# A change to a kernel

A Trainium2 kernel in Tile. Each change is traced through the code before it is run; then its result is given, and at the end why.

## The inputs

From the reference program:

~~~python
D_MODEL = 1024
BATCH = 1
SEQ = 256
DEPTH = 2
GRID_W = 64
NA_HEADS = 8
NA_HEAD_DIM = 64
NA_WIDTH = NA_HEADS * NA_HEAD_DIM
NA_ROWS = 8
NA_COLS = 16
Q_BLOCK_COLS = 16
KEY_BAND_COLS = Q_BLOCK_COLS + NA_COLS
N_COL_BLOCKS = GRID_W // Q_BLOCK_COLS
F_GROUPS = 4
F_GROUP_DIM = 128
F_WIDTH = F_GROUPS * F_GROUP_DIM
IN_COLS = 3 * NA_WIDTH + F_WIDTH + 2 * D_MODEL
D_FF = 2816
RMS_EPS = 1e-6
D_MIX = D_MODEL
N_MIXERS = 4
D_GROUP = D_MIX // N_MIXERS
MLA_HEADS = 4
MLA_Q_RANK = D_MODEL // 4
MLA_KV_RANK = D_MODEL // 8
MLA_NOPE = 64
MLA_ROPE = 32
MLA_V = D_GROUP // MLA_HEADS
ROPE_THETA = 10000.0
CONV_WIDTH = 3
CONV_CH = D_GROUP
POOL_WINDOWS = (2, 4, 8, 16)
POOL_GROUPS = len(POOL_WINDOWS)
POOL_CH = D_GROUP // POOL_GROUPS
SWA_HEADS = 4
SWA_KV_HEADS = 2
SWA_HEAD_DIM = D_GROUP // SWA_HEADS
SWA_WINDOW = 128
BLOCK = 128
D_FF_2 = -(-8 * D_MODEL // (3 * 256)) * 256
D_IN = sum(IN_SPLITS)
_drawn_inputs = setup_inputs
def setup_inputs(seed=0):
    out = dict(first_inputs(seed))
    for name, value in second_inputs(seed + 1).items():
        if name != "x":
            out[name + "_2"] = value
    return out
def setup_inputs(seed=0):
    import zlib
    import numpy as np
    out = dict(_drawn_inputs(seed))
    spreads = {}
    factors = {}
    for name, (base, spread) in spreads.items():
        noise = np.random.default_rng([zlib.crc32(name.encode()), seed]).standard_normal(out[name].shape)
        drawn = base * np.exp(spread * noise) if base else spread * noise
        out[name] = __import__('jax').numpy.asarray(drawn.astype(out[name].dtype))
    for name, factor in factors.items():
        out[name] = (out[name] * factor).astype(out[name].dtype)
    return out
~~~

## The kernel

This version passes the check below. Parts that the changes do not touch are left out, as marked.

~~~python
from collections import defaultdict, deque
from contextlib import ExitStack
import concourse.bass as bass
import concourse.tile as tile
from concourse import mybir
from concourse._compat import with_exitstack
F32 = mybir.dt.float32
F32R = mybir.dt.float32r
AF = mybir.ActivationFunctionType
ALU = mybir.AluOpType
PSUM = bass.MemoryType.PSUM
T = 256
D = 1024
KD = 8
DFF = 2816
KF = DFF // 128
EPS = 1e-6
NEG = -1.0e30
RAW_BUFS = 4
# ... lines 20 to 26 stand in the diff
        self.blocks = blocks
        self.off = [0]
        for _, n in blocks:
            self.off.append(self.off[-1] + 128 * n)
        self.n_load = 0
        self.raw = {}
        self.hi = {}
        self.lo = {}
        self.dest = {}
        self.jobs = []
        self.rank = []
        r = 0
        for b, (kind, n) in enumerate(blocks):
            self.rank.append(r if kind == "w" else None)
            if kind == "w":
                r += 1
            half = n // 2 // 2 * 2
            self.jobs.append((b, 0, half, False))
            self.jobs.append((b, half, n, True))
# ... lines 46 to 49 left out
        self.next = 0
# ... lines 51 to 54 left out
            t = self.pool.tile([128, BLOCK], F32, tag="raw", name="raw", bufs=RAW_BUFS)
# ... lines 56 to 89 left out
        hi, _ = self._tiles(b)
        self.nc.scalar.activation(out=hi[:, s:e], in_=self.raw[b][:, s:e], func=AF.Copy)
        self.n_hi += 1
    def _low(self):
        b, s, e, last = self.jobs[self.n_lo]
        hi, lo = self._tiles(b)
        self.nc.vector.tensor_tensor(
            out=lo[:, s:e], in0=self.raw[b][:, s:e], in1=hi[:, s:e].bitcast(F32), op=ALU.subtract
# ... lines 98 to 103 left out
    def pump(self, pieces=1, upto=None):
# ... lines 105 to 110 left out
        if pieces and self._behind():
            pieces += 1
        for _ in range(pieces):
# ... lines 114 to 119 left out
    def get(self):
        b = self.next
        self.next += 1
        self.pump(upto=b)
        n = self.blocks[b][1]
        return self.hi.pop(b)[:, 0:n], self.lo.pop(b)[:, 0:n]
    def skip(self, b):
        self.pump(upto=b)
        self.next = b + 1
    def retire(self):
        self.retired += 1
class Model:
    def __init__(self, ctx, tc, a, out, blocks, phases):
        self.tc = tc
        nc = self.nc = tc.nc
        self.a = a
        self.out = out
        self.phases = phases
        self.const = ctx.enter_context(tc.tile_pool(name="const", bufs=1))
        self.wp = ctx.enter_context(tc.tile_pool(name="wp", bufs=1))
        self.tp = ctx.enter_context(tc.tile_pool(name="tp", bufs=2))
        self.ps = ctx.enter_context(tc.tile_pool(name="ps", bufs=1, space=PSUM))
        self.w = Weights(nc, self.wp, a["wpack"], blocks)
        self.waiting = deque()
        self.chain = deque()
# ... lines 145 to 155 stand in the diff
            for j, (l, r) in enumerate(((ah, bh), (ah, bl), (al, bh))):
                self.nc.tensor.matmul(
                    out=ps, lhsT=l, rhs=r, start=(i == 0 and j == 0), stop=(i == n - 1 and j == 2)
                )
    def bank(self, tag, bufs):
        if sum(x == tag for x, _ in self.later) >= bufs:
            self.flush()
        return self.ps.tile([128, 512], F32, tag=tag, name=tag, bufs=bufs)
    def b_mm(self):
        return self.bank("mm", 4)
# ... lines 166 to 171 left out
    def tmp(self, tag="tmp", n=T, bufs=4, dt=F32):
        return self.tp.tile([128, n], dt, tag=tag, name=tag, bufs=bufs)
    def tt(self, out, a, b, op=ALU.mult):
        self.nc.vector.tensor_tensor(out=out, in0=a, in1=b, op=op)
    def stt(self, out, a, s, b, op0, op1):
        self.nc.vector.scalar_tensor_tensor(out=out, in0=a, scalar=s, in1=b, op0=op0, op1=op1)
    def act(self, out, in_, func=AF.Copy, **kw):
        self.nc.scalar.activation(out=out, in_=in_, func=func, **kw)
    def split(self, hi, lo, src, tag=None):
        self.act(hi, src)
        self.later.append((tag, lambda: self.tt(lo, src, hi.bitcast(F32), ALU.subtract)))
    def split_scaled(self, hi, lo, src, s, tag=None):
        self.act(hi, src, scale=s)
        self.later.append((tag, lambda: self.stt(lo, src, s, hi.bitcast(F32), ALU.mult, ALU.subtract)))
    def flush(self):
        todo, self.later = self.later, []
        for _, f in todo:
            f()
    def at(self, k, fn):
        self.plan[self.t + k].append(fn)
    def tick(self, fn=None, pieces=1, mode=None):
        mode = mode or self.mode
        self.t += 1
        old, self.later = self.later, []
        if fn is not None:
            self.waiting.append(fn)
        if self.chain:
            self.chain.popleft()()
        if not self.chain:
            while self.waiting:
                self.waiting.popleft()()
        for _, f in old:
            f()
        for f in self.plan.pop(self.t, ()):
            f()
        if mode == "first":
            self.flush()
        self.w.pump(pieces)
        if mode != "next":
            self.flush()
    def drain(self):
        while self.chain:
            self.chain.popleft()()
# ... lines 215 to 217 left out
        while self.plan:
            self.t += 1
            for f in self.plan.pop(self.t, ()):
# ... lines 221 to 223 left out
    def start_norm(self, parts, scale2=None, name="r"):
        nc = self.nc
        st = {}
        m = len(parts)
        def first():
            p = self.b_po()
            for i, (sq, n) in enumerate(parts):
                for t in range(2):
                    for j, s in enumerate(sq):
# ... lines 233 to 238 left out
            if scale2 is None:
                n = parts[0][1]
                if all(q[1] == n for q in parts):
                    nc.vector.tensor_scalar(
                        out=ms, in0=p[:, 0:2 * m], scalar1=1.0 / n, scalar2=EPS, op0=ALU.mult, op1=ALU.add
                    )
                else:
                    for i, (_, n) in enumerate(parts):
                        nc.vector.tensor_scalar(
                            out=ms[:, 2 * i:2 * i + 2], in0=p[:, 2 * i:2 * i + 2], scalar1=1.0 / n, scalar2=EPS,
                            op0=ALU.mult, op1=ALU.add,
                        )
                nc.gpsimd.tensor_tensor(out=col, in0=ms, in1=self.mhalf[:, 0:2 * m], op=ALU.pow)
            else:
                n = parts[0][1]
                nc.vector.tensor_scalar(
                    out=ms, in0=p[:, 0:4], scalar1=1.0 / n, scalar2=None, op0=ALU.mult
                )
                nc.vector.tensor_scalar(
                    out=ms[:, 0:2], in0=ms[:, 0:2], scalar1=EPS, scalar2=None, op0=ALU.add
                )
                nc.gpsimd.tensor_tensor(out=col[:, 0:2], in0=ms[:, 0:2], in1=self.mhalf[:, 0:2], op=ALU.pow)
                self.tt(ms[:, 2:4], ms[:, 2:4], col[:, 0:2])
                self.tt(ms[:, 2:4], ms[:, 2:4], col[:, 0:2])
                nc.vector.tensor_scalar(
                    out=ms[:, 2:4], in0=ms[:, 2:4], scalar1=EPS, scalar2=None, op0=ALU.add
                )
                nc.gpsimd.tensor_tensor(out=col[:, 2:4], in0=ms[:, 2:4], in1=self.mhalf[:, 0:2], op=ALU.pow)
                self.tt(col[:, 2:4], col[:, 2:4], col[:, 0:2])
            st["col"] = col
            self.later.append((None, lambda: st.update(dg=[diag(i) for i in range(m)])))
        def diag(i):
            dg = self.tmp("dg", T, 2)
            for t in range(2):
                at = 2 * i + t
                nc.vector.tensor_scalar(
                    out=dg[:, t * 128:(t + 1) * 128], in0=self.ident, scalar1=st["col"][:, at:at + 1],
                    scalar2=None, op0=ALU.mult,
                )
            return dg
        def second():
# ... lines 280 to 284 left out
            if name in "cg":
                row = self.sp.tile([128, T * m], F32, tag="nrow", name="row")
            else:
                row = self.tmp(name + "row", T * m, 1)
            self.act(row, p[:, 0:T * m])
            st["row"] = [row[:, T * j:T * (j + 1)] for j in range(m)]
        return st, first, second
    def main_norm(self, ss, ss2=None):
# ... lines 293 to 297 left out
        self.chain.append(f)
        self.chain.append(s)
    def half_row(self):
        st = self.r
        def f():
            h = self.fp.tile([128, T], F32, name="rhalf")
            self.act(h, st["row"][0], scale=0.5)
            st["half"] = h
        self.chain.append(f)
    def x_split(self, m, g):
        self.split_scaled(self.xop[:, m, 0:T], self.xop[:, m, T:2 * T], self.x[:, m, :], g[:, m:m + 1])
    def x_square(self, m, g2=None, pool=False):
        x = self.x[:, m, :]
        for tag, gg in (("ss", None), ("ss2", g2))[:1 if g2 is None else 2]:
            kw = {} if gg is None else {"scale": gg[:, m:m + 1]}
            if m == 0:
                acc = self.tmp(tag, T, 1)
                setattr(self, tag, acc)
                self.act(acc, x, AF.Square, **kw)
            else:
                acc = getattr(self, tag)
                sq = self.tmp("sq", T, 3)
                self.act(sq, x, AF.Square, **kw)
                eng = self.nc.gpsimd if pool else self.nc.vector
                self.later.append(
                    (None, lambda acc=acc, sq=sq: eng.tensor_tensor(out=acc, in0=acc, in1=sq, op=ALU.add)))
    def x_ready(self, m, g, g2=None, pool=False):
# ... lines 325 to 327 left out
        if m == KD - 1:
            self.flush()
    def ffn(self, half, g, g2=None):
        nc, w = self.nc, self.w
        r = self.r
        with self.tc.tile_pool(name="ffn", bufs=1) as fp:
            self.fp = fp
            self.mode = "after"
            if half:
                self.half_row()
            hop = fp.tile([128, KF, 2 * T], F32R, name="hop")
            xo = self.xop
            def chunk(m):
                hi, lo = w.get()
                hi = hi.rearrange("p (k c) -> p k c", k=KD)
                lo = lo.rearrange("p (k c) -> p k c", k=KD)
                pg, pu = self.b_mm(), self.b_mm()
# ... lines 345 to 362 stand in the diff
            for m in range(KF):
                chunk(m)
            def outc(m):
                p = self.b_mm()
                for half_k in range(2):
                    hi, lo = w.get()
                    hi = hi.rearrange("p (k c) -> p k c", k=KF // 2)
# ... lines 370 to 386 stand in the diff
            for m in range(KD):
                outc(m)
            self.drain()
    def attn_s(self, st, q, k, keys, bias, sink=None):
        nc = self.nc
        off = [0, keys[0]]
        w = keys[0] + keys[1]
        p = self.b_sc()
        for t in range(2):
            c = slice(t * 128, (t + 1) * 128)
            self.mm(p[:, off[t]:off[t] + keys[t]],
# ... lines 398 to 403 left out
        at = [off[t] + e * t for t in range(2)]
# ... lines 405 to 407 left out
        for t in range(2):
            o = s[:, at[t]:at[t] + keys[t]]
            nc.vector.tensor_tensor_reduce(
                out=o, in0=p[:, off[t]:off[t] + keys[t]], in1=bias[t], scale=1.0,
                scalar=-3.0e38 if sink is None else sink, op0=ALU.add, op1=ALU.max, accum_out=mx[:, t:t + 1],
            )
        nc.vector.tensor_scalar(out=nm, in0=mx, scalar1=-1.0, scalar2=None, op0=ALU.mult)
        for t in range(2):
            o = s[:, at[t]:at[t] + keys[t] + e]
            self.act(o, o, AF.Exp, bias=nm[:, t:t + 1], accum_out=sm[:, t:t + 1])
        st["s"], st["at"], st["keys"], st["sm"] = s, at, keys, sm
    def attn_n(self, st):
        s, at, keys = st["s"], st["at"], st["keys"]
        rc = self.tmp("rc", 2, 4)
        self.nc.vector.reciprocal(out=rc, in_=st["sm"])
        for t in range(2):
            o = s[:, at[t]:at[t] + keys[t]]
            if self.act_scale:
                self.act(o, o, scale=rc[:, t:t + 1])
            else:
                self.nc.vector.tensor_scalar(out=o, in0=o, scalar1=rc[:, t:t + 1], scalar2=None, op0=ALU.mult)
    def attn_t(self, st):
        s, at, keys = st["s"], st["at"], st["keys"]
# ... lines 431 to 433 left out
        for c in range(2):
            for t in range(2):
                if keys[t] > c * 128:
                    self.nc.tensor.transpose(
                        p[:, n:n + 128], s[:, at[t] + c * 128:at[t] + (c + 1) * 128], self.ident
# ... lines 439 to 442 left out
        pl = self.sp.tile([128, n], F32R, tag="pl", name="pl", bufs=self.pbufs)
        self.split(ph, pl, p[:, 0:n], "pt")
        st["p"], st["n"] = (ph, pl), n
    def attn_v(self, st, v, evac):
        po = self.b_po()
        ph, pl = st["p"]
        for c in range(2):
# ... lines 450 to 452 left out
            for j, (l, r) in enumerate(((vh, ph), (vh, pl), (vl, ph))):
# ... lines 454 to 457 left out
        evac(po[:, 0:T])
    def mixer1(self, l, g):
        nc, w = self.nc, self.w
        r = self.r
        xo = self.xop
        with ExitStack() as es:
            mp = es.enter_context(self.tc.tile_pool(name="mix", bufs=1))
            self.sp, self.pbufs, self.act_scale = mp, 3, False
            self.pbufs_s = 2
            self.mode = "first"
            qk = mp.tile([128, 8, 2 * T], F32R, name="qk")
            vh = mp.tile([128, 2, 512], F32R, name="vh")
            vl = mp.tile([128, 2, 512], F32R, name="vl")
            uh = mp.tile([128, 2, 512], F32R, name="uh")
            ul = mp.tile([128, 2, 512], F32R, name="ul")
            yna = mp.tile([128, 4, 2 * T], F32R, name="yna")
            yf = mp.tile([128, 4, 2 * T], F32R, name="yf")
            dh = mp.tile([128, 1280], F32R, tag="dh", name="dh")
            dl = mp.tile([128, 1280], F32R, name="dl")
            tgf = mp.tile([128, KD, T], F32, name="tgf")
            dft = next(b for b in range(w.next, len(w.blocks)) if w.blocks[b][0] == "dft")
            w.dest[dft] = (dh, dl)
            bias = {}
            def load_bias(h):
                bias[h] = mp.tile([128, 512], F32, tag="bias", name="bias", bufs=2)
# ... lines 483 to 485 left out
            def wide(b_hi, k=KD):
                return b_hi.rearrange("p (k c) -> p k c", k=k)
            heads = [dict() for _ in range(8)]
            def step_s(h):
# ... lines 490 to 492 left out
                self.attn_s(heads[h], (q[:, 0:T], q[:, T:]), (k[:, 0:T], k[:, T:]), (T, T),
# ... lines 494 to 496 left out
            def step_v(h):
                c, b = h // 2, 64 * (h % 2)
                def evac(po):
                    self.split(yna[b:b + 64, c, 0:T], yna[b:b + 64, c, T:], po[b:b + 64, :], "po")
                self.attn_v(heads[h], lambda kc: (vh[:, kc, c * 128:(c + 1) * 128], vl[:, kc, c * 128:(c + 1) * 128]), evac)
            def by_token(dst_h, dst_l):
                for b in range(2):
                    hi, lo = w.get()
                    hi, lo = wide(hi), wide(lo)
                    for t in range(2):
# ... lines 507 to 509 left out
                        self.mm(p[:, 0:T], [((xo[:, k, c], xo[:, k, cl]), (hi[:, k, :], lo[:, k, :])) for k in range(KD)])
                        def evac(p=p, t=t, b=b):
                            o = slice(b * 256, (b + 1) * 256)
                            self.split_scaled(dst_h[:, t, o], dst_l[:, t, o], p[:, 0:T], r["col"][:, t:t + 1], "mm")
                        if t:
                            w.retire()
                        self.tick(evac)
            dct = (dh[:, 0:1024].rearrange("p (k c) -> p k c", k=2), dl[:, 0:1024].rearrange("p (k c) -> p k c", k=2))
            pq = {}
            def four_a(j):
# ... lines 520 to 523 left out
                self.mm(p, [((uh[:, t, c], ul[:, t, c]), (dct[0][:, t, :], dct[1][:, t, :])) for t in range(2)])
                ph = mp.tile([128, 512], F32R, tag="ph", name="ph", bufs=3)
                pl = mp.tile([128, 512], F32R, tag="pl", name="pl", bufs=3)
                self.split(ph, pl, p, "sc")
                pq[j] = (ph, pl)
            def four_b(j):
                p = self.b_po()
                ph, pl = pq[j]
                self.mm(p[:, 0:T], [
                    ((dh[:, 1024 + 128 * i:1152 + 128 * i], dl[:, 1024 + 128 * i:1152 + 128 * i]),
                     (ph[:, T * i:T * (i + 1)], pl[:, T * i:T * (i + 1)])) for i in range(2)
                ])
                self.split(yf[:, j, 0:T], yf[:, j, T:], p[:, 0:T], "po")
            def gate(dst, which, m, p, r=r):
                t = self.tmp()
                self.tt(t, p[:, 0:T], r["row"][0])
                self.act(dst, t, AF.Tanh, scale=0.5, bias=self.hbias[:, l, which, m:m + 1])
            def gates(which, blocks, dst):
                for b in blocks:
                    hi, lo = w.get()
                    hi, lo = wide(hi), wide(lo)
                    for i in range(2):
                        c = slice(i * 128, (i + 1) * 128)
                        p = self.b_mm()
                        self.mm(p[:, 0:T], [((hi[:, k, c], lo[:, k, c]), (xo[:, k, 0:T], xo[:, k, T:])) for k in range(KD)])
# ... lines 549 to 551 left out
                        self.tick(lambda p=p, m=m: gate(dst(m), which, m, p))
            def outs(y, blk, evac):
                hi, lo = w.get()
                hi, lo = wide(hi, 4), wide(lo, 4)
                for i in range(4):
                    c = slice(i * 128, (i + 1) * 128)
                    p = self.b_mm()
                    self.mm(p[:, 0:T], [((hi[:, k, c], lo[:, k, c]), (y[:, k, 0:T], y[:, k, T:])) for k in range(4)])
# ... lines 560 to 577 left out
            base = self.t + 1
            for j in range(4):
                self.plan[base + 14 + 2 * j].append(lambda j=j: four_a(j))
                self.plan[base + 16 + 2 * j].append(lambda j=j: four_b(j))
            for h in range(8):
                t0 = base + 6 + 2 * h
                for d, fn in ((0, step_s), (2, lambda h: self.attn_n(heads[h])), (3, lambda h: self.attn_t(heads[h])),
                              (5, step_v)):
                    self.plan[t0 + d].append(lambda fn=fn, h=h: fn(h))
            for b in range(4):
                hi, lo = w.get()
                hi, lo = wide(hi), wide(lo)
                for i in range(2):
                    c = slice(i * 128, (i + 1) * 128)
                    p = self.b_mm()
                    self.mm(p[:, 0:T], [((hi[:, k, c], lo[:, k, c]), (xo[:, k, 0:T], xo[:, k, T:])) for k in range(KD)])
                    def evac(p=p, ch=2 * b + i):
                        t = self.tmp()
                        self.stt(t, p[:, 0:T], 0.125 if ch < 4 else 1.0, r["row"][0], ALU.mult, ALU.mult)
                        self.split(qk[:, ch, 0:T], qk[:, ch, T:], t)
                    if i:
                        w.retire()
                    self.tick(evac)
# ... lines 601 to 611 left out
    def w_o(self, yop, f, g):
        nc, w = self.nc, self.w
        for b in range(2):
            ps = [self.b_mm() for _ in range(4)]
            for h in range(2):
                hi, lo = w.get()
                hi, lo = (v.rearrange("p (k c) -> p k c", k=4) for v in (hi, lo))
                for i in range(4):
                    c = slice(i * 128, (i + 1) * 128)
                    for k in range(4):
                        for j, (l, o) in enumerate(((hi, 0), (hi, T), (lo, 0))):
# ... lines 623 to 626 left out
                    def evac(p=ps[i], m=4 * b + i):
                        x = self.x[:, m, :]
                        self.stt(x, p[:, 0:T], f, x, ALU.mult, ALU.add)
                        self.x_ready(m, g, pool=m < KD - 1)
# ... lines 631 to 633 left out
                    self.tick(evac if h else None, pieces=0 if last else i % 2, mode="first" if last else "next")
    def mixer2(self, l, g):
        nc, w = self.nc, self.w
        r = self.r
        xo = self.xop
        A = l
        with ExitStack() as es:
            mp = es.enter_context(self.tc.tile_pool(name="mix", bufs=1))
            self.sp, self.pbufs, self.act_scale = mp, 2, True
            self.pbufs_s = 3
            self.mode = "first"
            uqw = mp.tile([128, 2048], F32R, tag="u", name="uqw")
            uqw = (uqw[:, 0:1024], uqw[:, 1024:2048])
            ukw = (mp.tile([128, 768], F32R, name="ukh"), mp.tile([128, 768], F32R, name="ukl"))
            ub = next(b for b in range(w.next, len(w.blocks)) if w.blocks[b][0] == "uq")
            w.dest[ub] = uqw
            w.dest[ub + 1] = ukw
            early = mp.tile([128, 12, T], F32, tag="el", name="early")
            cf, csq, xy = early[:, 0:3, :], early[:, 3:6, :], early[:, 6:8, :]
            cop = mp.tile([128, 3, 2 * T], F32R, tag="cop", name="cop")
            kop = mp.tile([128, 4, 2 * T], F32R, name="kop")
            qm = mp.tile([128, 4, 2 * T], F32R, name="qm")
            vm = (mp.tile([128, 2, 256], F32R, name="vmh"), mp.tile([128, 2, 256], F32R, name="vml"))
            kqs = mp.tile([128, 4, 2 * T], F32R, tag="kqs", name="kqs")
            ksw, qsw = kqs[:, 0:2, :], kqs[:, 2:4, :]
            vs = (mp.tile([128, 2, 128], F32R, name="vsh"), mp.tile([128, 2, 128], F32R, name="vsl"))
            c2 = mp.tile([128, 8 * T + 36], F32, name="c2")
# ... lines 661 to 667 left out
            late = {}
            def open_late():
                t = mp.tile([128, 12 * T + 40], F32, tag="el", name="late")
                late["y"] = t[:, 0:8 * T].rearrange("p (g i t) -> p g i t", g=4, i=2)
                late["z"] = t[:, 8 * T:10 * T + 4].rearrange("p (i t) -> p i t", i=2)
                late["up"] = t[:, 10 * T + 4:12 * T + 36].rearrange("p (i t) -> p i t", i=2)
                nc.vector.memset(late["z"][:, :, 0:2], 0.0)
                nc.vector.memset(late["up"][:, :, 0:16], 0.0)
            def v3(v, k):
                return v.rearrange("p (k c) -> p k c", k=k)
            row = lambda: r["row"][0]
            def ev_c(i):
                def f(p):
                    self.tt(cf[:, i, :], p, row())
                    self.act(csq[:, i, :], cf[:, i, :], AF.Square)
                    self.split_scaled(cop[:, i, 0:T], cop[:, i, T:], cf[:, i, :], self.cg[:, A, i:i + 1])
                    if i == 2:
                        st["n"], a, b = self.start_norm(
                            [([csq[:, 0, :], csq[:, 1, :]], 256), ([csq[:, 2, :]], 128)], name="c")
                        st["chain"] = (a, b)
                return f
            def up_q():
                w.pump(upto=ub + 1)
                qt = self.tmp()
                self.tt(qt, st["n"]["row"][0], self.tabs[:, 0, :])
                wh, wl = (v3(v, 2) for v in uqw)
                for h in range(0, 4, 2):
                    p = self.b_mm().rearrange("p (a t) -> p a t", a=2)
                    for i in range(2):
                        c = slice((h + i) * 128, (h + i + 1) * 128)
                        self.mm(p[:, i, :], [((wh[:, k, c], wl[:, k, c]), (cop[:, k, 0:T], cop[:, k, T:])) for k in range(2)])
                    t = early[:, 8 + h:10 + h, :]
                    self.tt(t, p, qt.unsqueeze(1).to_broadcast([128, 2, T]))
                    self.split(qm[:, h:h + 2, 0:T], qm[:, h:h + 2, T:], t)
            def up_kv():
                wh, wl = (v[:, 0:512] for v in ukw)
                rk = st["n"]["row"][1]
                ck = (cop[:, 2, 0:T], cop[:, 2, T:])
                for h in range(0, 4, 2):
                    p = self.b_mm().rearrange("p (a t) -> p a t", a=2)
                    for i in range(2):
                        c = slice((h + i) * 64, (h + i + 1) * 64)
                        self.mm(p[0:64, i, :], [((wh[:, c], wl[:, c]), ck)])
                    t = late["y"][0:64, 0 if h == 0 else 3, :, :]
                    self.tt(t, p[0:64], rk[0:64].unsqueeze(1).to_broadcast([64, 2, T]))
                    self.split(kop[0:64, h:h + 2, 0:T], kop[0:64, h:h + 2, T:], t)
                p = self.b_po()
                for t in range(2):
# ... lines 716 to 718 left out
                    self.mm(q, [((cop[:, 2, c], cop[:, 2, cl]), (wh[:, 256:512], wl[:, 256:512]))])
# ... lines 720 to 722 left out
            def ev_xy(i):
                def f(p):
                    xf = xy[:, i, :]
                    self.tt(xf, p, row())
                    self.act(ksw[0:64, i, 0:T], xf[0:64], AF.Copy)
                    self.act(ksw[64:128, i, 0:T], xf[0:64], AF.Copy)
                    def low():
                        self.tt(ksw[0:64, i, T:], xf[0:64], ksw[0:64, i, 0:T].bitcast(F32), ALU.subtract)
                        self.act(ksw[64:128, i, T:], ksw[0:64, i, T:].bitcast(F32))
                    self.later.append((None, low))
                    if i == 1:
                        a, b = xy[64:128, 0, :], xy[64:128, 1, :]
                        self.tt(a, a, self.tabs[64:128, 1, :])
                        self.tt(b, b, self.tabs[64:128, 2, :])
                        self.tt(a, a, b, ALU.add)
                        a4 = a.unsqueeze(1).to_broadcast([64, 4, T])
                        self.act(kop[64:128, :, 0:T], a4)
                        def rope_low():
                            self.tt(b, a, kop[64:128, 0, 0:T].bitcast(F32), ALU.subtract)
                            self.act(kop[64:128, :, T:], b.unsqueeze(1).to_broadcast([64, 4, T]))
                        self.later.append((None, rope_low))
                return f
            def ev_v(p):
                vf = self.tmp()
                self.tt(vf, p, row())
                def turn():
                    pt = self.b_pt()
# ... lines 750 to 756 stand in the diff
                    self.stt(t, p, 0.125, row(), ALU.mult, ALU.mult)
                    self.split(qsw[:, i, 0:T], qsw[:, i, T:], t)
# ... lines 759 to 780 stand in the diff
                    y = late["y"][:, 1, i, :]
                    t = self.tmp()
                    self.tt(t, p, row())
                    nc.gpsimd.tensor_tensor(out=y, in0=y, in1=t, op=ALU.mult)
                return f
            def ev_up(i):
                def f(p):
                    if not late:
                        open_late()
                    uu = late["up"][:, i, :]
                    u = uu[:, 16:T + 16]
                    self.tt(u, p, row())
                    n = T + 16
                    a = mp.tile([128, n], F32, tag="pa", name="pa")
                    s = late["y"][:, 2, i, :]
                    def add(dst, src, lag, lo, hi, d0=16, f0=16):
                        nc.gpsimd.tensor_tensor(
                            out=dst[lo:hi, f0 - 16 + d0:], in0=src[lo:hi, f0:n], in1=src[lo:hi, f0 - lag:n - lag], op=ALU.add)
                    if i == 0:
                        add(s, uu, 1, 0, 64, 0)
                        add(a, uu, 1, 64, 128, 16, 14)
                        add(s, a, 2, 64, 128, 0)
                    else:
                        b = mp.tile([128, n], F32, tag="pb", name="pb")
                        add(a, uu, 1, 0, 128, 16, 1)
                        add(b, a, 2, 0, 128, 16, 3)
                        add(s, b, 4, 0, 64, 0)
                        add(a, b, 4, 64, 128, 16, 7)
                        add(s, a, 8, 64, 128, 0)
                return f
            def pool_diff(i):
                s = late["y"][:, 2, i, :]
                self.tt(s[:, 0:16], s[:, 0:16], self.pfix[:, i, :])
                self.stt(s, s, self.pinv[:, i:i + 1], late["up"][:, i, 16:T + 16], ALU.mult, ALU.subtract)
                so = mp.tile([128, 512], F32R, tag="so", name="so")
                self.split(so[:, 0:T], so[:, T:], s)
                sos[i] = so
            sos = {}
            def mix(i):
# ... lines 820 to 822 left out
                self.mm(q[:, 0:T], [((ukw[0][:, c], ukw[1][:, c]), (so[:, 0:T], so[:, T:]))])
                self.act(late["y"][:, 2, i, :], q[:, 0:T], scale=self.pscale[:, A, i:i + 1])
            yops = {}
            gn = {}
            def g_square(gg):
                if "sq" not in late:
                    late["sq"] = mp.tile([128, 3, 2, T], F32, tag="cop", name="gsq")
                sq = late["sq"][:, (0, 1, 0, 2)[gg]]
                self.act(sq, late["y"][:, gg], AF.Square)
                gn[gg] = self.start_norm([([sq[:, 0, :], sq[:, 1, :]], 256)], name="g")
            def g_sum(gg):
                gn[gg][1]()
            def g_row(gg):
                gn[gg][2]()
                tag = "u" if gg in (1, 2) else "kqs"
                if tag not in late:
                    late[tag] = mp.tile([128, 4, 2 * T], F32R, tag=tag, name="yop")
                y = late["y"][:, gg]
                self.tt(y, y, gn[gg][0]["row"][0].unsqueeze(1).to_broadcast([128, 2, T]))
                for i in range(2):
                    k = 2 * gg + i
                    o = yops[k] = late[tag][:, 2 * (gg in (1, 3)) + i, :]
                    self.split_scaled(o[:, 0:T], o[:, T:], y[:, i, :], self.mg[:, A, k:k + 1])
            heads = [dict() for _ in range(8)]
            def step_s(h):
                if h < 4:
# ... lines 849 to 851 left out
                    sink = self.sinks[:, A, h:h + 1]
# ... lines 853 to 856 left out
                self.attn_s(heads[h], (q[:, 0:T], q[:, T:]), (k[:, 0:T], k[:, T:]), (128, 256), bias, sink)
            def step_v(h):
                hh = h % 4
                c, b = hh // 2, 64 * (hh % 2)
                if h < 4:
                    grp, src = 3, 64 * c
                    v = lambda kc: (vs[0][:, kc, :], vs[1][:, kc, :])
                else:
                    grp, src = 0, b
                    v = lambda kc: (vm[0][:, kc, c * 128:(c + 1) * 128], vm[1][:, kc, c * 128:(c + 1) * 128])
                def evac(po):
                    self.act(late["y"][b:b + 64, grp, c, :], po[src:src + 64, :])
# ... lines 869 to 896 stand in the diff
                hi, lo = v3(hi, KD), v3(lo, KD)
                for i in range(2):
                    c = slice(i * 128, (i + 1) * 128)
                    p = self.b_mm()
# ... lines 901 to 907 stand in the diff
                for j in range(4):
                    p = self.b_mm()
                    for i in range(2):
                        c = slice((2 * j + i) * 128, (2 * j + i + 1) * 128)
                        self.mm(p[:, i * T:(i + 1) * T], [
                            ((hi[:, n, c], lo[:, n, c]), (yops[k][:, 0:T], yops[k][:, T:])) for n, k in enumerate(ks)
                        ])
                    def add(p=p, j=j):
                        x = self.x[:, 2 * j:2 * j + 2, :]
# ... lines 917 to 923 stand in the diff
                ps = [self.b_mm() for _ in range(4)]
                def half(i, part):
                    c = slice(i * 128, (i + 1) * 128)
                    ks = ((0, 2), (1, 3)) if part == 0 else ((2, 0), (3, 1))
                    for n, k in ks:
                        for j, (l, o) in enumerate(((hi, 0), (hi, T), (lo, 0))):
                            nc.tensor.matmul(
                                out=ps[i][:, 0:T], lhsT=l[:, n, c], rhs=yops[k][:, o:o + T],
                                start=(n == 0 and j == 0), stop=(n == 3 and j == 2),
                            )
# ... lines 934 to 940 stand in the diff
                    half(i, 1)
                    p = ps[i]
                    def evac(p=p, m=4 * b + i):
                        x = self.x[:, m, :]
                        self.tt(x, x, p[:, 0:T], ALU.add)
# ... lines 946 to 952 stand in the diff
        cp = self.const
        self.x = cp.tile([128, KD, T], F32, name="x")
        self.xop = cp.tile([128, KD, 2 * T], F32R, name="xop")
        npp = a["pp"].shape[1]
        pp = cp.tile([128, npp], F32, name="pp")
        self.ident = cp.tile([128, 128], F32, name="ident")
        self.ones = cp.tile([128, 128], F32, name="ones")
        self.mhalf = cp.tile([128, 8], F32, name="mhalf")
        self.hbias = cp.tile([128, 2, 2, KD], F32, name="hbias")
        nc.scalar.dma_start(out=pp, in_=a["pp"])
        hk = KD // 2
# ... lines 964 to 969 left out
        at = 0
        def take(n):
            nonlocal at
            at += n
            return pp[:, at - n:at]
# ... lines 975 to 981 left out
        self.cw = take(12).rearrange("p (l j k) -> p l j k", l=2, j=3)
# ... lines 983 to 987 left out
        gg = cp.tile([128, KD], F32, name="gg")
        for m in range(KD):
# ... lines 990 to 995 left out
        for m in range(KD):
            self.x_square(m, pool=True)
            self.flush()
        for l in range(2):
            if l == 0:
                self.chain.append(lambda: (self.act(self.hbias, gb, scale=0.5), self.tt(gg, g_fin, g_at[:, 0, :])))
# ... lines 1002 to 1012 left out
            else:
                self.ffn(True, gg, g_fin)
            if self.stop():
                return
        for l in range(2):
            if l == 0:
# ... lines 1019 to 1022 left out
                def materialise(ms):
                    for m in ms:
                        x = self.x[:, m, :]
                        self.act(x, x, scale=g_fin[:, m:m + 1])
                        nc.gpsimd.tensor_tensor(out=x, in0=x, in1=st["row"][0], op=ALU.mult)
                def share():
                    both["row"] = [st["row"][1]]
                    both["col"] = st["col"][:, 2:4]
                    self.at(3, lambda: materialise(range(4)))
                    self.at(5, lambda: materialise(range(4, KD)))
                self.chain.append(share)
# ... lines 1034 to 1044 left out
        row = self.r["row"][0]
        o = self.x
        for m in range(KD):
            self.stt(o[:, m, :], self.x[:, m, :], g_fin2[:, m:m + 1], row, ALU.mult, ALU.mult)
# ... lines 1049 to 1062 left out
def _layout(inp):
    import numpy as np
    f = np.float32
    A = {k: np.asarray(v, f) for k, v in inp.items()}
    blocks, parts = [], []
    def add(w, kind="w"):
        k = w.shape[0] // 128
        b = w.reshape(k, 128, w.shape[1]).transpose(1, 0, 2).reshape(128, -1)
        blocks.append((kind, b.shape[1]))
        parts.append(b.reshape(-1))
    def raw(b, kind):
        blocks.append((kind, b.shape[1]))
        parts.append(np.ascontiguousarray(b, f).reshape(-1))
    def cols(w, n=256):
        for c in range(0, w.shape[1], n):
            add(w[:, c:c + n])
    def ffn(w_in, w_out):
        for m in range(KF):
            c = m * 128
            add(np.concatenate([w_in[:, c:c + 128], w_in[:, DFF + c:DFF + c + 128]], 1))
        for m in range(KD):
            for h in range(2):
                add(w_out[h * DFF // 2:(h + 1) * DFF // 2, m * 128:(m + 1) * 128])
# ... lines 1086 to 1092 left out
    for l in range(2):
        ffn(A["ffn1_w_in"][l], A["ffn1_w_out"][l])
        w = A["mix_w_in"][l]
# ... lines 1096 to 1098 left out
        cols(A["f_w_out"][l], 512)
        for b in range(2):
            cols(w[:, 2048 + 512 * b:2560 + 512 * b])
            add(A["na_w_out"][l][:, 512 * b:512 * b + 512])
        wo = A["mix_w_o"][l]
        for b in range(2):
            for h in range(2):
                add(wo[512 * h:512 * h + 512, 512 * b:512 * b + 512])
        ffn(A["ffn2_w_in"][l], A["ffn2_w_out"][l])
# ... lines 1108 to 1110 left out
    order = np.concatenate([
# ... lines 1112 to 1159 left out
    half = 16
# ... lines 1161 to 1202 left out
~~~

## The check

Each version is built for the chip and then run in the instruction-level simulator with its race detector on. The run must end, and the outputs must be finite and agree with the reference within bounds. A version can fail by a data race, a semaphore race, a deadlock, NaN or inf, wrong values, a read of memory that it has not written, or a refusal by the build. The simulator fills memory that was never written with NaN and refuses most reads of bytes that still belong to an earlier tile. Tile gives a tile its slot at its first write; tiles of one tag take their slots in the order in which the code first writes them, while other ready work may be reordered; a deadlock over slots is found when the kernel is built. The race detector takes semaphore waits and drains, with what follows from them, as order. Queue order serves between TensorE's matmuls and transposes, except in the row-tile case below; on another engine it does not order a compute instruction's write after an earlier compute instruction's read, whatever the distance. It also counts as data races, when nothing orders them, two engines on one PSUM bank and 32-partition quadrant, reads included; two matmuls from different row tiles of one tiling mode into one bank and quadrant; and two Pool instructions in which different Q7 cores both read or both write the same 16 partitions, the cores being counted from each operand's start partition. A wait on an engine's compute instruction covers its earlier compute instructions. Most reads of SBUF or PSUM bytes last written under another tensor's name are refused, padding included.

## Change 1, to the kernel above

~~~diff
--- before.py
+++ after.py
@@ -20,7 +20,18 @@
 OP_BUFS = 3
 HI_LEAD = 3
 BLOCK = 2048
-W_P = ((0, 0, 0, 1), (1, 1, 0, 0))
+PLAN2 = {
+    "chain": (4, 5), "up": (6, 9),
+    "heads": (
+        (6, 7, 9, 11), (7, 8, 10, 12), (8, 9, 11, 13), (9, 10, 12, 14),
+        (11, 12, 14, 16), (12, 13, 15, 17), (13, 14, 16, 19), (14, 15, 17, 20),
+    ),
+    "pool": ((10, 11), (11, 12)),
+    "groups": ((21, 22, 23), (16, 18, 20), (12, 13, 14), (14, 15, 16)),
+    "pieces": (1, 1, 1, 1, 1, 1, 1, 1, 1, 1, 1, 1, 1, 1, 1, 1, 0, 1, 0, 1, 0, 1, 0, 1, 1, 0, 0, 0, 1, 1, 1, 0, 0),
+    "modes": "ffffffffffffffff" "ffffffff" "fnnnn" "nnnf",
+    "turn": 1, "taps": (0, 1),
+}
 class Weights:
     def __init__(self, nc, pool, wpack, blocks):
         self.nc, self.pool, self.wpack = nc, pool, wpack
@@ -145,11 +156,8 @@
         self.plan = defaultdict(list)
         self.later = []
         self.t = 0
-        self.when = (
-            (6, 7, 9, 11), (7, 8, 10, 12), (8, 9, 11, 13), (9, 10, 12, 14),
-            (11, 12, 14, 16), (12, 13, 15, 16.5), (13, 14, 16, 17.5), (14, 15, 16.5, 18),
-        )
         self.mode = "after"
+        self.plan2 = PLAN2
     def mm(self, ps, terms):
         n = len(terms)
         for i, ((ah, al), (bh, bl)) in enumerate(terms):
@@ -345,18 +353,29 @@
                 st = {}
                 for i, p in enumerate((pg, pu)):
                     c = slice(i * 128, (i + 1) * 128)
-                    self.mm(p[:, 0:T], [((hi[:, k, c], lo[:, k, c]), (xo[:, k, 0:T], xo[:, k, T:])) for k in range(KD)])
+                    for k in range(KD):
+                        nc.tensor.matmul(out=p, lhsT=hi[:, k, c], rhs=xo[:, k, :], start=k == 0, stop=False)
+                        nc.tensor.matmul(out=p[:, 0:T], lhsT=lo[:, k, c], rhs=xo[:, k, 0:T], start=False, stop=k == KD - 1)
                     def gate():
                         gs = self.tmp()
-                        self.tt(gs, pg[:, 0:T], r["row"][0])
+                        self.act(gs, pg[:, T:])
+                        self.tt(gs, pg[:, 0:T], gs, ALU.add)
+                        self.tt(gs, gs, r["row"][0])
                         sl = self.tmp()
-                        self.act(sl, gs, AF.Silu)
                         st["sl"] = sl
+                        st["todo"] = 1
+                        def silu():
+                            if st.pop("todo", 0):
+                                self.act(sl, gs, AF.Silu)
+                        st["f"] = silu
+                        self.later.append((None, silu))
                     def up():
                         hh = self.tmp()
-                        self.tt(hh, pu[:, 0:T], st["sl"])
-                        st["hh"] = hh
-                        self.split(hop[:, m, 0:T], hop[:, m, T:], hh)
+                        st["f"]()
+                        self.act(hh, pu[:, T:])
+                        self.tt(hh, pu[:, 0:T], hh, ALU.add)
+                        self.tt(hh, hh, st["sl"])
+                        self.later.append((None, lambda: (self.act(hop[:, m, 0:T], hh), self.tt(hop[:, m, T:], hh, hop[:, m, 0:T].bitcast(F32), ALU.subtract))))
                     if i == 1:
                         w.retire()
                     self.tick((gate, up)[i])
@@ -370,17 +389,16 @@
                     lo = lo.rearrange("p (k c) -> p k c", k=KF // 2)
                     for k in range(KF // 2):
                         kk = half_k * (KF // 2) + k
-                        for j, (l, rr) in enumerate(((hi, 0), (hi, T), (lo, 0))):
-                            nc.tensor.matmul(
-                                out=p[:, 0:T], lhsT=l[:, k, :], rhs=hop[:, kk, rr:rr + T],
-                                start=(kk == 0 and j == 0), stop=(kk == KF - 1 and j == 2),
-                            )
+                        nc.tensor.matmul(out=p, lhsT=hi[:, k, :], rhs=hop[:, kk, :], start=kk == 0, stop=False)
+                        nc.tensor.matmul(out=p[:, 0:T], lhsT=lo[:, k, :], rhs=hop[:, kk, 0:T], start=False, stop=kk == KF - 1)
                     w.retire()
                     if half_k == 0:
                         self.tick(None, pieces=2)
                 def evac():
                     t = self.tmp()
-                    self.tt(t, p[:, 0:T], r["half"] if half else r["row"][0])
+                    self.act(t, p[:, T:])
+                    self.tt(t, p[:, 0:T], t, ALU.add)
+                    self.tt(t, t, r["half"] if half else r["row"][0])
                     self.tt(self.x[:, m, :], self.x[:, m, :], t, ALU.add)
                     self.x_ready(m, g, g2)
                 self.tick(evac, pieces=2 if m < KD - 1 else 0)
@@ -750,7 +768,7 @@
                     for t in range(2):
                         nc.tensor.transpose(pt[:, t * 128:(t + 1) * 128], vf[:, t * 128:(t + 1) * 128], self.ident)
                     self.split(vs[0], vs[1], pt[:, 0:256].rearrange("p (a t) -> p a t", a=2), "pt")
-                self.at(1, turn)
+                self.at(self.plan2["turn"], turn)
             def ev_q(i):
                 def f(p):
                     t = self.tmp()
@@ -759,22 +777,24 @@
                 return f
             def ev_gc(i):
                 def f(p):
-                    self.tt(late["y"][:, 1, i, :], p, row())
+                    if i == 0:
+                        late["row2"] = mp.tile([128, T], F32, tag="pb", name="row2")
+                        self.act(late["row2"], row(), AF.Square)
+                    self.tt(late["y"][:, 1, i, :], p, late["row2"])
                 return f
             def ev_uc(i):
                 def f(p):
                     z = late["z"]
-                    zz = z[:, i, 2:T + 2]
                     y = late["y"][:, 1, i, :]
-                    self.tt(zz, p, row())
-                    nc.gpsimd.tensor_tensor(out=zz, in0=zz, in1=y, op=ALU.mult)
-                    nc.gpsimd.tensor_scalar(
-                        out=y, in0=z[:, i, 0:T], scalar1=self.cw[:, A, 0, i:i + 1], scalar2=None, op0=ALU.mult)
-                    for j in (1, 2):
-                        tap = mp.tile([128, T + 16], F32, tag="pa", name="tap")[:, 0:T]
-                        nc.gpsimd.tensor_scalar(
-                            out=tap, in0=z[:, i, j:T + j], scalar1=self.cw[:, A, j, i:i + 1], scalar2=None, op0=ALU.mult)
-                        nc.gpsimd.tensor_tensor(out=y, in0=y, in1=tap, op=ALU.add)
+                    self.tt(z[:, i, 2:T + 2], p, y)
+                    def tap(j):
+                        w = self.cw[:, l, j, i:i + 1]
+                        if j == 0:
+                            self.act(y, z[:, i, 0:T], scale=w)
+                        else:
+                            self.stt(y, z[:, i, j:T + j], w, y, ALU.mult, ALU.add)
+                    self.at(pl["taps"][0], lambda: tap(0))
+                    self.at(pl["taps"][1], lambda: (tap(1), tap(2)))
                 return f
             def ev_gb(i):
                 def f(p):
@@ -869,28 +889,29 @@
                 self.attn_v(heads[h], v, evac)
             units = [ev_c(0), ev_c(1), ev_c(2), ev_q(0), ev_xy(0), ev_v, ev_xy(1), ev_q(1),
                      ev_up(0), ev_up(1), ev_gc(0), ev_uc(0), ev_gc(1), ev_uc(1), ev_gb(0), ev_gb(1)]
-            n_u = len(units)
             base = self.t + 1
-            def plan(u, fn, *args):
-                k = u if u < n_u else n_u + 2 * (u - n_u)
-                self.plan[base + int(k)].append(lambda: fn(*args))
-            plan(4, lambda: st["chain"][0]())
-            plan(5, lambda: st["chain"][1]())
-            plan(6, up_q)
-            plan(9, up_kv)
+            pl = self.plan2
+            def plan(k, fn, *args):
+                self.plan[base + k].append(lambda: fn(*args))
+            plan(pl["chain"][0], lambda: st["chain"][0]())
+            plan(pl["chain"][1], lambda: st["chain"][1]())
+            plan(pl["up"][0], up_q)
+            plan(pl["up"][1], up_kv)
             steps = (step_s, lambda h: self.attn_n(heads[h]), lambda h: self.attn_t(heads[h]), step_v)
-            for h, us in enumerate(self.when):
-                for u, fn in zip(us, steps):
-                    plan(u, fn, h)
-            plan(10, pool_diff, 0)
-            plan(11, mix, 0)
-            plan(11, pool_diff, 1)
-            plan(12, mix, 1)
-            for gg, u0, u1, u2 in ((2, 12, 13, 14), (3, 14, 15, 16), (1, 16, 17, 18), (0, 18.5, 19, 19.5)):
-                plan(u0, g_square, gg)
-                plan(u1, g_sum, gg)
-                plan(u2, g_row, gg)
-            for b in range(n_u // 2):
+            for h in range(8):
+                for k, fn in zip(pl["heads"][h], steps):
+                    plan(k, fn, h)
+            for i in range(2):
+                plan(pl["pool"][i][0], pool_diff, i)
+                plan(pl["pool"][i][1], mix, i)
+            for gg in (2, 3, 1, 0):
+                for k, fn in zip(pl["groups"][gg], (g_square, g_sum, g_row)):
+                    plan(k, fn, gg)
+            order = iter(zip(pl["pieces"], pl["modes"]))
+            def step(fn=None):
+                pieces, mode = next(order)
+                self.tick(fn, pieces=pieces, mode={"f": "first", "a": "after", "n": "next"}[mode])
+            for b in range(len(units) // 2):
                 if w.blocks[w.next][0] == "uq":
                     w.next += 2
                 hi, lo = w.get()
@@ -901,7 +922,7 @@
                     self.mm(p[:, 0:T], [((hi[:, k, c], lo[:, k, c]), (xo[:, k, 0:T], xo[:, k, T:])) for k in range(KD)])
                     if i:
                         w.retire()
-                    self.tick(lambda p=p, f=units[2 * b + i]: f(p[:, 0:T]))
+                    step(lambda p=p, f=units[2 * b + i]: f(p[:, 0:T]))
             for ks in ((4, 5), (6, 7)):
                 hi, lo = w.get()
                 hi, lo = v3(hi, 2), v3(lo, 2)
@@ -917,7 +938,7 @@
                         self.tt(x, x, p.rearrange("p (a t) -> p a t", a=2), ALU.add)
                     if j == 3:
                         w.retire()
-                    self.tick(add, pieces=j % 2)
+                    step(add)
             for b in range(2):
                 hi, lo = w.get()
                 hi, lo = v3(hi, 4), v3(lo, 4)
@@ -934,7 +955,7 @@
                 if b == 0:
                     for i in range(4):
                         half(i, 0)
-                    self.tick(pieces=1)
+                    step()
                 for i in range(4):
                     if b == 1:
                         half(i, 0)
@@ -946,7 +967,7 @@
                         self.x_ready(m, g, pool=m < KD - 1)
                     if i == 3:
                         w.retire()
-                    self.tick(evac, pieces=W_P[b][i], mode="next" if i < 3 or b == 0 else "first")
+                    step(evac)
             self.drain()
     def build(self):
         nc, a = self.nc, self.a
~~~

### Trace

1. The diff, in order.
 - `W_P` goes; a `PLAN2` dictionary of tick offsets, pieces and modes arrives.
 - `self.when` goes; `self.plan2 = PLAN2`.
 - ffn chunk: each k issues a 512-wide matmul `hi × xo[:, k, :]` into a whole "mm" bank, then a 256-wide `lo × xh`. `gate` and `up` add the two halves, and Silu and the hop split become deferred calls. Tag "tmp" is touched.
 - outc: the same matmul form over `hop`, 22 k values; `evac` adds the halves.
 - `turn` delay is read from the plan (1).
 - `ev_gc`: new tile `row2` in tag "pb". `ev_uc`: taps move from Pool to ACT and DVE, without the "pa" tap tile.
 - mixer2 schedule: integer offsets, and a `step` that takes 33 pieces/modes.

2. Does the schedule keep its order? The old rule is `n_u + 2 * (u - n_u)` with n_u = 16: 16.5 gives 17, 17.5 gives 19, 18 gives 20, 18.5 gives 21, 19.5 gives 23. Head 5 (12, 13, 15, 16.5) is now (12, 13, 15, 17); head 6 ends at 19; head 7 is (14, 15, 17, 20). Group 1 was 16, 17, 18 and is 16, 18, 20; group 0 was 18.5, 19, 19.5 and is 21, 22, 23. The appends still go chain, up, heads, pool, groups. Within one tick pool_diff 0, mix 0 and pool_diff 1 stay at 10, 11, 11. Every offset is the old one.

3. Does `next(order)` run out? Calls: 16 units, 4 + 4 adds, one extra step plus 4 for b = 0, 4 for b = 1, so 33. `pieces` is 16 ones, eight of 0,1, then 1,0,0,0,1, then 1,1,0,0: 33. `modes` is 16 + 8 + 5 + 4 = 33. The old values were `j % 2`, 1, then `W_P` rows (0,0,0,1) and (1,1,0,0). The old modes were "first" up to the extra step, then "next" until the final "first". They match entry by entry, so weight pumping in mixer2 is unchanged.

4. PSUM in chunk. `pg` is `[128, 512]` F32, 2048 bytes, exactly one bank; `pg` and `pu` are separate tiles. At k = 0 the start matmul clears the bank's bits and writes all 512 columns: hi·xh in 0:256, hi·xl in 256:512. The lo matmul has `start=False` and accumulates on 0:256, whose bits are set. At k = 3 both accumulate. At k = 7 the lo one carries `stop`. No second start falls in the bank, so no partial sum is lost.

5. Suspicion: columns 256:512 never see `stop=True`, though `gate` reads them. The Trainium skill says the last-matmul flag behaves as no flag and allows a synchronised read of a partial sum. The values are complete after k = 7's 512-wide matmul, and the read of `pg[:, T:]` is a tracked dependency on the TensorE writes. Nothing printed turns the missing stop into a fault.

6. Operands: `xop` is `[128, KD, 512]` F32R, so the moving operand is 512 wide, the limit. `four_a` already runs 512-wide F32R matmuls. hi·xh + hi·xl + lo·xh is the same three-term product as `mm`.

7. Evacuation. `self.act(gs, pg[:, T:])` is an ACT read; then DVE reads `pg[:, 0:T]` with `gs` as second input. Could the two engines meet in one bank? DVE needs `gs`, which that ACT instruction produces, so they are ordered by data. Each DVE instruction has one PSUM input. `up` repeats it on `pu` through `hh`, and outc through `t`.

8. Deferred Silu, ordinary trip (m = 5): gate runs in its tick and appends `silu`; mode "after" flushes at the tick's end, so `sl` is written one tick before `up`. `st.pop("todo", 0)` makes the second call do nothing. First trip with a filled chain: gate 0, up 0 and gate 1 may run in one tick. Then `st["f"]()` in `up` writes `sl` before its read, as this call stands before `self.tt(hh, hh, st["sl"])`.

9. Tag "tmp", 4 slots, for that crowded tick. First writes: gs0, sl0, hh0, gs1, then sl1 in the flush. sl1 needs gs0's slot, whose last reader, silu 0, is earlier in the code. The flush order is silu 0 (empty), hop split 0, silu 1. No cycle. In the steady trip the live set is at most gs and sl, or sl and hh.

10. hop: the lambda writes both halves from `hh` at the flush of the same tick. For m = 21 this precedes outc(0), which reads `hop[:, 0, :]` first and kk = 21 last. Every one of the 512 columns is written. `m` and `hh` are per-call locals, so late binding does no harm.

11. outc: kk = 0 starts on 512 columns; kk = 21 has stop on the lo matmul; between the halves only `tick(None)` runs, and `p` stays its own bank. The bank is freed after the ACT and DVE reads in `evac`, one tile per m against four.

12. Tag "pb", one slot: `b` is first written in `ev_up(1)`, unit 9, and last read in the Pool add into `a`. `row2` is first written in `ev_gc(0)`, unit 10, later in code, so the slot wait looks backward only. It holds 256 columns within 272, all written by ACT before `ev_gc` reads, and unit 12 reads it again. No later "pb" follows in this mixer.

13. Conv values: y = p_g·row², z = p_u·y, equal to the old (p_u·row)(p_g·row). `z[:, :, 0:2]` is zeroed by `open_late` at unit 8; z columns 2:258 are written by the tt. Tap 0 writes y only after z has read it, a hazard Tile tracks. Taps 1 and 2 read z[1:257] and z[2:258]. `l` equals `A`. `w` and `y` have `[128, 1]` and `[128, 256]` shapes, legal on ACT and DVE.

14. Does `self.at(0, ...)` miss its tick? Waiting functions run before `self.plan.pop(self.t, ())` in `tick`, so tap 0 runs in the same tick. For i = 0: unit 11, taps 1 and 2 in tick 12, `ev_gb(0)` in 14. For i = 1: unit 13, taps in tick 14, `ev_gb(1)` in 15. `g_square` of group 1 comes at 16. `pl` is bound before any unit runs. The Pool multiply of y after DVE taps is a cross-engine dependency on a Tile tile, so it gets a wait.

15. Weighing: no certain fault was found. The riskiest new access is the read of `pg[:, T:]` beside the accumulations on `pg[:, 0:T]`. It closes with `start=k == 0` on the 512-wide matmul and with `gs` carrying the ACT-to-DVE order. A remaining doubt is a builder check on the unstopped half or on timing of slots in lines left out. The forecast is that the version passes.

Verdict before the run: it passes the check (chance of passing: 86 in 100).

### Result

The version passed the check.

## Why change 1 passed

A near version deadlocked:

~~~text
DeadlockException: Deadlock detected!
Tile tmp_255 (needed by I-277, InstActivation from kernel.py::187) is waiting for a slot of tag 'tmp' (without tag= or offset=, a tile's tag is its name) of pool 'tp' (bufs=4); all of that tag's slots are held by tmp_251, tmp_256, tmp_260, tmp_265.
Tile raw_307 (needed by I-308, InstDMACopy from kernel.py::71) is waiting for a slot of tag 'raw' (without tag= or offset=, a tile's tag is its name) of pool 'wp' (bufs=4); all of that tag's slots are held by raw_109, raw_174, raw_205, raw_270.
[cut]
~~~

From that version to this one:

~~~diff
--- before.py
+++ after.py
@@ -364,7 +364,13 @@
                         sl = self.tmp()
                         st["sl"] = sl
-                        self.later.append((None, lambda: self.act(sl, gs, AF.Silu)))
+                        st["todo"] = 1
+                        def silu():
+                            if st.pop("todo", 0):
+                                self.act(sl, gs, AF.Silu)
+                        st["f"] = silu
+                        self.later.append((None, silu))
                     def up():
                         hh = self.tmp()
+                        st["f"]()
                         self.act(hh, pu[:, T:])
                         self.tt(hh, pu[:, 0:T], hh, ALU.add)
~~~

The easiest place to break is the deferred Silu in the ffn `chunk`. `tick` holds functions in `self.waiting` until `self.chain` is empty, so several `gate` and `up` calls can run in one tick, before the flush that runs `self.later`.

In the near version the Silu sat only in `self.later`. Each such `gate` and `up` then first-writes `gs` and `hh`, while `sl` waits for the flush. The message shows an activation waiting for `tmp_255` with the four "tmp" slots held by `tmp_251`, `tmp_256`, `tmp_260` and `tmp_265`. Likely `tmp_255` is the first `sl` and the holders are two `gs` and two `hh`; the message does not name them. The first `gs` is freed only after its Silu, and the first `hh` only after its hop split, which ACT issues behind that Silu, so nothing moves. The waiting `raw_307` is likely a consequence.

The line that prevents it is `st["f"]()` in `up`, ahead of `self.act(hh, pu[:, T:])`: it emits the Silu, and so the first write of `sl`, before `hh`. `st.pop("todo", 0)` keeps the flush from emitting it again. With two pairs, `sl` of the second can take the first `gs` slot and its `hh` can take the first `sl` slot; both last readers come earlier in the code. The rule, that slots go at first write in code order within a tag, is stated in the section "The check".

The trace in hindsight. The forecast was right. Steps 8 and 9 decided it: the Silu call before `hh`, and a slot count with no cycle. Step 9's list, "First writes: gs0, sl0, hh0, gs1, then sl1 in the flush", likely stops short: the near version's four holders fit two pairs in one tick, which adds hh1 and puts sl1 inside the second `up`. Its conclusion still holds on that recount. The chain's length depends partly on left-out lines, so step 8's "may run in one tick" was a guess. Step 15 misjudges the risk in "The riskiest new access is the read of `pg[:, T:]`": the near run shows the deferred first write of `sl` to be riskier. The result settles step 15's doubt about a builder check on the half without `stop`, for this build and simulator only; the chip was not run.

To carry over. When a tile's first write is deferred to a later flush, list the first writes of its tag in code order for a tick that runs several queued functions. Check that the deferred write is emitted before its consumer's tile takes a slot.
